# A change to a kernel

A Trainium2 kernel in raw Bass. Each change is traced through the code before it is run; then its result is given, and at the end why.

## The inputs

From the reference program:

~~~python
D_MODEL = 1024
BATCH = 1
SEQ = 512
DEPTH = 2
DEC_BATCH = 8
DEC_SEQ = 1
PAST_LEN = 2048
PAGE_SIZE = 128
N_A_LAYERS = DEPTH // 2
N_B_LAYERS = DEPTH - N_A_LAYERS
GLA_HEADS = 4
GLA_DK = D_MODEL // 2 // GLA_HEADS
GLA_DV = D_MODEL // GLA_HEADS
GLA_GATE_RANK = 16
GLA_GATE_NORM = 16.0
GLA_CHUNK = 64
MLA_HEADS = 8
MLA_Q_RANK = 3 * D_MODEL // 8
MLA_KV_RANK = D_MODEL // 4
MLA_NOPE = 64
MLA_ROPE = 32
MLA_QK = MLA_NOPE + MLA_ROPE
MLA_V = 64
ROPE_THETA = 10000.0
Q_BLOCK = 128
MOE_GROUPS = 4
MOE_EXP_PER_GROUP = 4
MOE_EXPERTS = MOE_GROUPS * MOE_EXP_PER_GROUP
MOE_TOP_K = 2
MOE_D_FF = D_MODEL // 4
NORM_EPS = 1e-6
kernel_name = 'yoco_gla_mla_hmoe_step'
F32 = jnp.float32
~~~

The reference program's inputs, by name, type and shape:

~~~text
x_prompt: float32 [1, 512, 1024]
x_sample: float32 [8, 1, 1024]
c_prompt: float32 [1, 1024]
c_sample: float32 [8, 1024]
state_gla: float32 [1, 8, 4, 128, 256]
cache_ckv: float32 [160, 128, 256]
cache_krope: float32 [160, 128, 32]
page_table: int32 [8, 16]
ada_w: float32 [2, 1024, 6144]
ada_b: float32 [2, 6144]
mix_norm: float32 [2, 1024]
ffn_norm: float32 [2, 1024]
gla_w_in: float32 [1, 1024, 3088]
gla_w_gate_up: float32 [1, 16, 512]
gla_b_gate: float32 [1, 512]
gla_out_norm: float32 [1, 256]
gla_w_out: float32 [1, 1024, 1024]
mla_w_dq: float32 [1, 1024, 384]
mla_q_lat_norm: float32 [1, 384]
mla_w_uq: float32 [1, 384, 768]
mla_q_norm: float32 [1, 96]
mla_w_out: float32 [1, 512, 1024]
kv_in_norm: float32 [1024]
kv_w_dkv: float32 [1024, 288]
kv_lat_norm: float32 [256]
kv_w_uk: float32 [256, 8, 64]
kv_w_uv: float32 [256, 8, 64]
kv_k_norm: float32 [96]
moe_w_group: float32 [2, 1024, 4]
moe_b_group: float32 [2, 4]
moe_w_router: float32 [2, 1024, 16]
moe_b_router: float32 [2, 16]
moe_w_gate: float32 [2, 16, 1024, 256]
moe_w_up: float32 [2, 16, 1024, 256]
moe_w_down: float32 [2, 16, 256, 1024]
~~~

## The kernel

This version passes the check below. Parts that the changes do not touch are left out, as marked.

~~~python
from contextlib import ExitStack, contextmanager
import numpy as np
import concourse.bass as bass
from concourse import mybir
F32 = mybir.dt.float32
I32 = mybir.dt.int32
U32 = mybir.dt.uint32
ALU = mybir.AluOpType
ACT = mybir.ActivationFunctionType
AX = mybir.AxisListType
P = 128
D = 1024
KD = D // P
NP, NS = 512, 8
T = NP + NS
HT = T // 2
QT = NP // P
EPS = 1e-6
GH, DK, DV, GR = 4, 128, 256, 16
C = 64
NC = NP // C
MH, NOPE, ROPE, MV = 8, 64, 32, 64
QK = NOPE + ROPE
QR, KVR = 384, 256
PAST, PAGE = 2048, 128
NPG = PAST // PAGE
PSL = 8
PROW = KVR + ROPE
NE, NG, NEG, FF = 16, 4, 4, 256
BIG = 1.0e30
# ... lines 31 to 33 left out
SLOTS = 4
# ... lines 35 to 39 left out
MIXN, FFNN, ADAB, GBIAS, ONORM, KVIN, QLAT, KVLAT, QNN, QNR, KNN, KNR = 0, 16, 32, 128, 132, 134, 142, 145, 147, 148, 149, 150
NVEC = 151
# ... lines 42 to 81 left out
FIRST = {}
_n = 0
for _s, _k in STAGES:
    FIRST[_s] = _n
    _n += _k
RING = {f"ada{j}": (j % SLOTS, j // SLOTS + 1) for j in range(24)}
# ... lines 88 to 97 left out
LAST_USE = {"ada20": 21, "ada21": 22, "ada22": 23, "ada23": 24}
# ... lines 99 to 101 left out
    LAST_USE[_name] = FIRST[_stage] + _k
# ... lines 103 to 109 left out
class Order:
# ... lines 111 to 116 left out
    def __call__(self, ins, sem=None, hold=True):
        sem = sem or self.own
        self.c[sem.name] = self.c.get(sem.name, 0) + 1
        ins.then_inc(sem, 1)
        if sem not in self.open:
# ... lines 122 to 124 left out
    def settle(self):
        for sem in self.open:
            self.eng.wait_ge(sem, self.value(sem))
        self.open = []
    @contextmanager
    def loop(self, trips, per):
        per = {s.name: k for s, k in per}
        start = dict(self.c)
        with self.eng.Fori(0, trips) as i:
            self.i, self.per = i, per
            yield i
            self.settle()
        self.i = None
        for name in set(self.c) | set(per):
            got = self.c.get(name, 0) - start.get(name, 0)
            assert got == per.get(name, 0), (name, got, per)
            self.c[name] = start.get(name, 0) + trips * got
def trunk_program(nc, io):
    with ExitStack() as ctx:
        def sb(name, shape, dt=F32):
            return ctx.enter_context(nc.sbuf_tensor(name, shape, dt))
        def sem(name):
            return ctx.enter_context(nc.semaphore(name))
        PS = ctx.enter_context(nc.psum_tensor("PS", [P, 8, 512], F32))
        CONST = sb("CONST", [P, NCONST])
        VEC = sb("VEC", [P, NVEC])
        WRT = sb("WRT", [P, 2, KD, NG + NE])
        BRT = sb("BRT", [P, 2, NG + NE])
        PTB = sb("PTB", [1, NS * NPG], I32)
        EPST = sb("EPST", [P, 1])
        CT = sb("CT", [P, KD, 1 + NS])
        IDX = sb("IDX", [P, NCH, NE], U32)
        HOLD = sb("HOLD", [1, 2])
        IDXO = sb("IDXO", [P, 1], U32)
        FLAG = sb("FLAG", [1, 1], I32)
        MOD = sb("MOD", [P, 2 * 6 * KD, 1 + NS])
        AM = sb("AM", [P, KD, 1 + NS])
        TS = sb("TS", [P, 2 * NS])
        RS = sb("RS", [P, 2, T])
        X = sb("X", [P, KD, T])
        H = sb("H", [P, KD, T])
        QB = sb("QB", [P, KD, T])
        O = sb("O", [P, KD, T])
        BE = sb("BE", [P, KD, T])
        VV = sb("VV", [P, 4096])
        VS = sb("VS", [NS, GH * DV])
        AT = sb("AT", [P, 1024])
        SST = sb("SST", [P, 3072])
        WB = sb("WB", [P, SLOTS, 4096])
        def ident(a=P, b=P, p=0, c=0):
            return CONST[p:p + a, ID + c:ID + c + b]
# ... lines 176 to 179 left out
        B = BE[:, 0:4, :]
        E = BE[:, 4:8, :]
        EF = E.rearrange("p a b -> p (a b)")
        HF = H[:, :, :].rearrange("p a b -> p (a b)")
        MROW = HF[0:32, 0:2048].rearrange("p (s n) -> p s n", s=SLOTS)
        MTURN = HF[:, 2048:2560].rearrange("p (s n c) -> p s n c", s=SLOTS, n=4)
# ... lines 186 to 196 stand in the diff
            return PS[0:m, 2 * s:2 * s + 2, 0:HT]
        psum_full, psum_free = sem("psum_full"), sem("psum_free")
        ring_full = [sem(f"ring_full{s}") for s in range(SLOTS)]
        consts_in, x_in, mla_consts_in = sem("consts_in"), sem("x_in"), sem("mla_consts_in")
        gate_up_in, pages_in = sem("gate_up_in"), sem("page_table_in")
        vec_order, act_order = sem("vec_order"), sem("act_order")
# ... lines 203 to 220 left out
        flag_ready = sem("flag_ready")
# ... lines 222 to 233 left out
        lat_ready, kr_ready, rope_ready = sem("lat_ready"), sem("kr_ready"), sem("rope_ready")
        sc_full, negmax_ready, exp_done, p_ready = sem("sc_full"), sem("negmax_ready"), sem("exp_done"), sem("p_ready")
# ... lines 236 to 241 stand in the diff
                                                                      sem("max_ready"), sem("max_full"),
                                                                      sem("shifted"), sem("p_exp"))
        sum_ready, sum_full, cpage_used, acc_full, acc_taken = (sem("sum_ready"), sem("sum_full"),
                                                                sem("cpage_used"), sem("acc_full"),
                                                                sem("acc_taken"))
        olat_ready, osam_full, y_ready = sem("olat_ready"), sem("osam_full"), sem("y_ready")
# ... lines 248 to 255 left out
        SCALE = float(QK) ** -0.5
# ... lines 257 to 261 left out
        QP, PR = (AT[:, 48 * i:48 * i + 48].rearrange("p (k s) -> p k s", k=6) for i in range(2))
        QL = AT[:, 96:224].rearrange("p (r s h) -> p r s h", r=2, s=NS)
        QRS = AT[0:ROPE, 224:288].rearrange("p (s h) -> p s h", s=NS)
        NEW, KRS, MX, LS, DG = AT[:, 288:352], AT[:, 352:480], AT[:, 480:544], AT[:, 544:608], AT[0:64, 608:672]
        OL = AT[:, 688:816].rearrange("p (r s h) -> p r s h", r=2, s=NS)
# ... lines 267 to 272 stand in the diff
        M1, M2, M3, X2 = (AT[:, 220 + 5 * i:225 + 5 * i] for i in range(4))
        W1, W2 = AT[:, 240:245], AT[:, 245:250]
# ... lines 275 to 292 left out
        NM, LN = TS[:, 0:2], TS[:, 2:4]
        block = ctx.enter_context(nc.Block())
        @block.sync
        def _(sp):
            sp.dma_start(CT[:, :, :], io["c"]).then_inc(consts_in, 16)
            sp.dma_start(VEC[:, :], io["vec"]).then_inc(consts_in, 16)
            def load(name, src, before=None, part=None):
                slot, use = RING[name]
                dst = WB[:, slot, :] if part is None else WB[:, slot, part[0]:part[1]]
                if before:
                    sp.wait_ge(psum_full, LAST_USE[before])
                sp.dma_start(dst, src).then_inc(ring_full[slot], 16)
            for j in range(SLOTS):
                load(f"ada{j}", io["ada"][0, j])
            sp.dma_start(X[:, :, :], io["x"]).then_inc(x_in, 16)
# ... lines 308 to 313 stand in the diff
                for s in range(SLOTS):
                    sp.wait_ge(psum_full, i * SLOTS + (s + 1 - SLOTS))
                    sp.dma_start(WB[:, s, :], io["ada"][bass.ds(i, 1), s].rearrange("a p n -> p (a n)"))\
                        .then_inc(ring_full[s], 16)
            for j, (name, before) in enumerate((("wq", "ada20"), ("wk", "ada21"), ("wv0", "ada22"), ("wv1", "ada23"),
                                                ("wr0", "wq"), ("wr1", "wk"), ("wo0", "wv0"), ("wo1", "wv1"))):
                load(name, io["gla"][j], before)
# ... lines 321 to 326 stand in the diff
                        sp.wait_ge(osam_full, 1)
                    else:
                        sp.wait_ge(psum_full, LAST_USE[before[2 + e]])
                    sp.dma_start(WB[:, 2 + e, 0:2048], dn[0, e]).then_inc(ring_full[2 + e], 16)
                with sp.Fori(1, NE // 2) as i:
                    for e in range(2):
# ... lines 333 to 336 left out
                        sp.dma_start(WB[:, 2 + e, 0:2048], dn[bass.ds(i, 1), e].rearrange("a p n -> p (a n)"))\
                            .then_inc(ring_full[2 + e], 16)
                o = ov[l]
                gun, dnn = gu.rearrange("i e p n -> (i e) p n"), dn.rearrange("i e p n -> (i e) p n")
                sp.wait_ge(flag_ready, l + 1)
                most = sp.value_load(FLAG[0:1, 0:1], min_val=0, max_val=T)
                with sp.If(most > CAP):
                    with sp.Fori(0, NE) as e:
                        for c in range(NCH - 1):
                            sp.wait_ge(o["go"], e * (NCH - 1) + (c + 1))
                            sp.dma_start(WB[:, 0, :], gun[bass.ds(e, 1)].rearrange("a p n -> p (a n)"))\
                                .then_inc(o["w_in"], 16)
                            sp.dma_start(WB[:, 2, 0:2048], dnn[bass.ds(e, 1)].rearrange("a p n -> p (a n)"))\
# ... lines 350 to 355 left out
            load("dq", io["dq"], part=(0, KD * QR))
# ... lines 357 to 362 stand in the diff
            sp.wait_ge(y_stored, 16)
            sp.wait_ge(stored, 16 * 3)
            for b in range(2):
# ... lines 366 to 372 stand in the diff
                if b >= 2:
# ... lines 374 to 387 left out
            pool.dma_start(SST[:, 0:NCONST2], io["const2"]).then_inc(mla_consts_in, 16)
            def experts(l):
                o, h = ov[l], HOLD[:, l:l + 1]
                def hold_wait(name, e, c, k):
                    pool.wait_ge(o["hold"], e * (2 * (NCH - 1)) + (2 * c + k + 1))
                    pool.wait_ge(o[name], e * (NCH - 1) + (c + 1))
                    nc.gpsimd.tensor_tensor(h, h, h, ALU.add).then_inc(o["hold"], 1)
# ... lines 395 to 405 left out
                for e in range(NE):
# ... lines 407 to 409 left out
                    pool.wait_ge(y_act, NE * l + e + 1)
                    pool.indirect_dma_start(io["outs"], bass.IndirectOffsetOnAxis(IDX[:, 0, e:e + 1], 0), YB[e % 2],
                                            None, bounds_check=2 * T - 1, oob_is_err=False)\
                        .then_inc(y_out[e % 2], 16)
                most = pool.value_load(FLAG[0:1, 0:1], min_val=0, max_val=T)
                with pool.If(most > CAP):
                    nc.gpsimd.memset(h, 0.0).then_inc(o["hold"], 1)
                    with pool.Fori(0, NE) as e:
                        for c in range(NCH - 1):
                            hold_wait("go", e, c, 0)
                            pool.indirect_dma_start(XG[0], None, io["rows"], bass.IndirectOffsetOnAxis(IDXO[:, 0:1], 0),
# ... lines 421 to 430 left out
            pool.wait_ge(lat_ready, 1)
# ... lines 432 to 457 stand in the diff
            mm = nc.tensor.matmul
            def slot_for(t):
                pe.wait_ge(psum_free, t.count())
# ... lines 461 to 463 left out
            def product(t, pairs, m=P, done=True):
# ... lines 465 to 469 left out
                last.then_inc(psum_full, 1)
# ... lines 471 to 475 left out
            with pe.Fori(0, 6) as i:
                for s in range(SLOTS):
                    pe.wait_ge(psum_free, i * SLOTS + (s + 1))
# ... lines 479 to 482 left out
                    last.then_inc(psum_full, 1)
# ... lines 484 to 503 left out
            for q in range(5):
# ... lines 505 to 510 left out
                last.then_inc(psum_full, 1)
            pe.wait_ge(decayed, 2)
            for q in range(QT):
                if q >= 2:
                    pe.wait_ge(prep_done, 2 * (q - 1))
                for h in range(GH):
                    nc.tensor.transpose(PS[:, q % 2, h * P:(h + 1) * P], QB[:, 4 + h, q * P:(q + 1) * P], ident())
                    for a in range(2):
                        sl = slice(q * P + a * C, q * P + (a + 1) * C)
# ... lines 520 to 522 left out
            for c in range(NC):
                q, lo = c // 2, C * (c % 2)
                if c == 0:
                    pe.wait_ge(prep_done, 2 * QT)
# ... lines 527 to 575 left out
            pe.wait_ge(psum_free, SLOTS + FIRST["r"] + 8)
# ... lines 577 to 581 left out
            def experts(l):
# ... lines 583 to 591 left out
                last.then_inc(psum_full, 1)
# ... lines 593 to 673 left out
                with pe.Fori(1, NE // 2) as i:
                    step(i, 0)
                    step(i, 1)
                hidden(NE // 2 - 1, 1)
                finish(NE // 2 - 1, 1)
                o = ov[l]
                most = pe.value_load(FLAG[0:1, 0:1], min_val=0, max_val=T)
                with pe.If(most > CAP):
                    for c in range(NCH - 1):
                        pe.wait_ge(o["table"], c + 1)
                        index_table(7).then_inc(o["table_full"], 1)
                    with pe.Fori(0, NE) as e:
# ... lines 686 to 727 left out
            pe.wait_ge(psum_free, SLOTS + t.n)
# ... lines 729 to 739 left out
            wukv = WB[:, RING["ukv"][0], :]
# ... lines 741 to 750 left out
            t = Turn("uv")
            for q in range(QT):
                s = slot_for(t)
                for k in range(2):
# ... lines 755 to 793 stand in the diff
                    lo = NOPE * (h % 2)
                    mm(PS[:, 3 * (h % 2), (r * 4 + h // 2) * 8:(r * 4 + h // 2) * 8 + 8],
                       wukv[lo:lo + NOPE, 2048 + (h // 2) * 256 + r * P:2048 + (h // 2) * 256 + (r + 1) * P],
                       QP[lo:lo + NOPE, h // 2, :], start=True, stop=True)
# ... lines 798 to 800 left out
            for h in range(MH):
                mm(PS[0:1, 2, h * 8:h * 8 + 8], const2(B64 + NOPE * (h % 2), 1), PR[:, h // 2, :],
                   start=True, stop=False)
# ... lines 804 to 827 stand in the diff
            mm(PS[:, 7, 0:64], const(ONE, P, 0, 64), DG, start=True, stop=True).then_inc(max_full, 1)
# ... lines 829 to 845 stand in the diff
                for r in range(2):
                    last = mm(PS[lo:lo + MV, 4, (h // 2) * 8:(h // 2) * 8 + 8],
                              wukv[:, 1024 + r * 512 + h * MV:1024 + r * 512 + (h + 1) * MV], OL[:, r, :, h],
                              start=(r == 0), stop=(r == 1))
            last.then_inc(osam_full, 1)
# ... lines 851 to 857 left out
        def _(act):
# ... lines 859 to 862 left out
            act.wait_ge(psum_free, SLOTS)
            with a.loop(6, [(mod_rows, SLOTS)]) as i:
                for s in range(SLOTS):
                    act.wait_ge(psum_full, i * SLOTS + (s + 1))
                    a(f(MROW[0:1 + NS, s, :], PS[0:1 + NS, 2 * s, :], ACT.Identity), mod_rows, hold=False)
            def rms(stage, n=1):
                t = Turn(stage)
                for j in range(n):
                    act.wait_ge(psum_full, t.count())
                    if j >= 2:
                        act.wait_ge(psum_free, SLOTS + t.n - 1)
# ... lines 874 to 878 left out
            act.wait_ge(psum_free, SLOTS + FIRST["gup"] + 4)
# ... lines 880 to 889 left out
            for n in range(8):
                act.wait_ge(psum_full, t.count())
                a(f(two(QB[:, n, :]), halves(t.slot()), ACT.Silu), silu_ready)
                t.n += 1
            def experts(l):
# ... lines 895 to 933 left out
                with a.loop(NE // 2 - 2, [(ht_ready, 2), (act_gated, 2), (y_act, 2)]) as j:
                    i = j + 2
                    step(i, 0)
                    step(i, 1)
                hidden(NE // 2 - 1, 1)
                output(NE // 2 - 1, 1)
                o = ov[l]
                most = act.value_load(FLAG[0:1, 0:1], min_val=0, max_val=T)
                with act.If(most > CAP):
                    with act.Fori(0, NE) as e:
                        for c in range(NCH - 1):
                            act.wait_ge(o["gu_full"], e * (NCH - 1) + (c + 1))
# ... lines 946 to 956 left out
                            .then_inc(pair_in[q % 2], 16)
# ... lines 958 to 977 stand in the diff
            act.wait_ge(shifted, 1)
            a(f(NEW, NEW, ACT.Exp))
            a(f(SC, SC, ACT.Exp), p_exp)
            experts(1)
        @block.vector
        def _(dve):
            v = Order(dve, vec_order)
            nv = nc.vector
            tt, ts, stt, cp, red = (nv.tensor_tensor, nv.tensor_scalar, nv.scalar_tensor_tensor, nv.tensor_copy,
                                    nv.tensor_reduce)
            def full(t):
                dve.wait_ge(psum_full, t.count())
# ... lines 990 to 1000 left out
            with v.loop(6, [(psum_free, SLOTS), (mod_turned, 4 * SLOTS)]) as i:
                for s in range(SLOTS):
                    dve.wait_ge(mod_rows, i * SLOTS + (s + 1))
# ... lines 1004 to 1016 left out
            def norm_modulate(stage, mod, gain):
# ... lines 1018 to 1024 left out
                for k in range(KD):
                    v(ts(H[:, k, 0:NP], H[:, k, 0:NP], AM[:, k, 0:1], MOD[:, mod + k, 0:1], ALU.mult, ALU.add),
                      h_ready, hold=False)
                v(tt(H[:, :, NP:T], H[:, :, NP:T], MOD[:, mod:mod + KD, 1:], ALU.add), h_ready)
            def residual(stage, mod):
                t = Turn(stage)
                for n in range(KD):
# ... lines 1032 to 1034 left out
                    v(stt(X[:, n, HT:NP], PS[:, 2 * s + 1, 0:NP - HT], g, X[:, n, HT:NP], ALU.mult, ALU.add),
                      hold=False)
# ... lines 1037 to 1060 left out
            for h in range(GH):
                v(nv.tensor_tensor_scan(E[:, h, 0:NP], const(SCAN, NP), B[:, h, 0:NP], 0.0, ALU.mult, ALU.add),
                  hold=False)
# ... lines 1064 to 1099 left out
            for b in range(NS):
# ... lines 1101 to 1104 left out
                for h in range(GH):
                    st = ST[:, b % 2, h * DV:(h + 1) * DV]
                    v(stt(st, st, B[:, h, NP + b:NP + b + 1],
                          PS[:, 2 * (b % 2) + h // 2, (h % 2) * DV:(h % 2 + 1) * DV], ALU.mult, ALU.add),
                      snew_ready, hold=False)
# ... lines 1110 to 1132 left out
            def experts(l):
# ... lines 1134 to 1162 left out
                for k in range(2):
                    v(ts(M1, CONST[:, TOK:TOK + 5], float(T * k), None, ALU.add))
                    v(tt(RK[k][:, :, 0, :], AK[k], M1.unsqueeze(2).to_broadcast([P, 5, NE]), ALU.mult))
                    v(cp(RK[k][:, :, 1, :], AK[k]))
                v(nv.memset(POS, 0.0))
                dve.wait_ge(pos_full, l + 1)
                v(cp(POS[:, 0:QT, :], PS[:, 0, 0:QT * NE].rearrange("p (q e) -> p q e", q=QT)), hold=False)
                v(cp(POS[0:NS, QT, :], PS[0:NS, 0, QT * NE:5 * NE]))
                v(red(M1[0:1, 0:1], PS[0:1, 1, 0:NE], AX.X, ALU.max))
                v(cp(FLAG[:, :], M1[0:1, 0:1]), flag_ready)
                for k in range(2):
                    v(tt(ATMP, AK[k], POS, ALU.mult))
                    v(red(PK[k], ATMP, AX.X, ALU.add))
                def one_hot_places(c, done):
                    for k in range(2):
                        v(ts(PC[k], PK[k], float(-CAP * c), None, ALU.add))
# ... lines 1179 to 1212 left out
                with v.loop(NE // 2 - 2, [(xt_ready, 2), (hid_ready, 2), (y_dve, 2)]) as j:
                    i = j + 2
                    step(i, 0)
                    step(i, 1)
                output(NE // 2 - 1, 1)
                v.settle()
                o = ov[l]
                most = dve.value_load(FLAG[0:1, 0:1], min_val=0, max_val=T)
                with dve.If(most > CAP):
                    w = Order(dve, o["table"])
                    for c in range(NCH - 1):
                        for k in range(2):
                            w(ts(PC[k], PK[k], float(-CAP * (c + 1)), None, ALU.add), more_step[l])
                            if CAP < P:
                                w(ts(M1, PC[k], float(CAP), 1024.0, ALU.is_ge, ALU.mult), more_step[l])
# ... lines 1228 to 1238 left out
                    with dve.Fori(0, NE) as e:
                        for c in range(NCH - 1):
                            n = e * (NCH - 1) + (c + 1)
                            cp(IDXO[:, :], IDX[:, c + 1, bass.ds(e, 1)]).then_inc(o["go"], 1)
                            dve.wait_ge(o["xt_full"], n)
                            cp(XT[0].rearrange("p (a k) n -> p a (k n)", a=2), PS[:, 0:2, :]).then_inc(o["xt"], 1)
# ... lines 1245 to 1247 left out
                            cp(HT_[0], PS[:, 4, 0:256]).then_inc(o["ht"], 1)
                            dve.wait_ge(o["down_full"], n)
                            cp(YB[0].rearrange("p (a n) -> p a n", a=2), PS[:, 5:7, :]).then_inc(o["y"], 1)
# ... lines 1251 to 1326 left out
            for n in range(6):
                r = normed()
                full(t)
                g, src = (KNN, O[:, n, :]) if n < 4 else (KNR, CKV[:, 2, :])
                v(stt(O[:, n, :], src, VEC[:, g:g + 1], r, ALU.mult, ALU.mult), psum_free)
            t = Turn("uv")
# ... lines 1333 to 1338 stand in the diff
                diag = PS[:, b, q * P:(q + 1) * P]
# ... lines 1340 to 1345 stand in the diff
                nk = (q + 1) * P
                if n + 1 < QT * MH:
                    if n >= 1:
                        dve.wait_ge(exp_done, n)
                    mask_max(n + 1)
                dve.wait_ge(exp_done, n + 1)
# ... lines 1352 to 1387 stand in the diff
            v(tt(SC, SC, SSQ, ALU.mult))
            SC4 = SC.rearrange("p (s g h) -> p s g h", s=NS, g=NPG)
            v(red(MX.rearrange("p (s h) -> p s h", s=NS), SC4.rearrange("p s g h -> p s h g"), AX.X, ALU.max))
# ... lines 1391 to 1400 left out
            v(red(LS.rearrange("p (s h) -> p s h", s=NS), SC4.rearrange("p s g h -> p s h g"), AX.X, ALU.add))
            v(tt(LS, LS, NEW, ALU.add), sum_ready)
# ... lines 1403 to 1419 stand in the diff
            v(cp(B[:, :, NP:T], PS[:, 4, 0:32].rearrange("p (k s) -> p k s", k=4)), attn_ready)
# ... lines 1421 to 1429 left out
def kernel(**inputs):
# ... lines 1431 to 1435 left out
    uq = w["mla_w_uq"][0].reshape(QR, MH, QK)
    uq = np.concatenate([uq[:, :, :NOPE].reshape(QR, -1), uq[:, :, NOPE:].reshape(QR, -1)], axis=1)
    dkv = w["kv_w_dkv"]
    dkv = np.concatenate([dkv[:, :KVR]] + [dkv[:, KVR:]] * 4, axis=1)
    uk, uv = w["kv_w_uk"].reshape(KVR, -1), w["kv_w_uv"].reshape(KVR, -1)
# ... lines 1441 to 1447 left out
    cache, cache_kr = w["cache_ckv"], w["cache_krope"]
    npool = cache.shape[0]
# ... lines 1450 to 1477 left out
    io, args = {}, {}
# ... lines 1479 to 1481 left out
        io[name] = nc.dram_tensor(f"in_{name}", a.shape, mybir.dt.from_np(a.dtype), kind="ExternalInput").ap()
    for name, shape in outs.items():
        io[name] = nc.dram_tensor(f"out_{name}", shape, F32, kind="ExternalOutput").ap()
# ... lines 1485 to 1492 left out
    sp = got["out_state_p"].reshape(P, GH, DV).transpose(1, 0, 2)[None, None]
# ... lines 1494 to 1496 left out
~~~

## The check

Each version is built for the chip and then run in the instruction-level simulator with its race detector on. The run must end, and the outputs must be finite and agree with the reference within bounds. A version can fail by a data race, a semaphore race, a deadlock, NaN or inf, wrong values, a read of memory that it has not written, or a refusal by the build. The simulator fills memory that was never written with NaN and refuses most reads of bytes that still belong to an earlier tile. The race detector takes semaphore waits and drains, with what follows from them, as order. Queue order serves between TensorE's matmuls and transposes, except in the row-tile case below; on another engine it does not order a compute instruction's write after an earlier compute instruction's read, whatever the distance. It also counts as data races, when nothing orders them, two engines on one PSUM bank and 32-partition quadrant, reads included; two matmuls from different row tiles of one tiling mode into one bank and quadrant; and two Pool instructions in which different Q7 cores both read or both write the same 16 partitions, the cores being counted from each operand's start partition. A wait on an engine's compute instruction covers its earlier compute instructions. Most reads of SBUF or PSUM bytes last written under another tensor's name are refused, padding included.

## Change 1, to the kernel above

~~~diff
--- before.py
+++ after.py
@@ -186,11 +186,11 @@
         V = VV[:, :].rearrange("p (t n) -> p t n", t=4)
         CKV = VV[:, 0:3 * T].rearrange("p (k t) -> p k t", k=3)
         VP = VV[:, 3 * T:3 * T + 2048].rearrange("p (k n) -> p k n", k=4)
-        KRT = VV[0:ROPE, 3 * T:3 * T + PSL * PAGE].rearrange("p (k n) -> p k n", k=PSL)
         S = SST[:, 0:1024]
         ST = SST[:, 1024:3072].rearrange("p (b n) -> p b n", b=2)
-        PG = SST[:, 0:PSL * PROW].rearrange("p (k n) -> p k n", k=PSL)
-        CN = SST[:, 0:PSL * KVR].rearrange("p (k n) -> p k n", k=PSL)
+        PG = WB[:, 1, 0:PSL * PROW].rearrange("p (k n) -> p k n", k=PSL)
+        KRT = WB[0:ROPE, 2, 0:PSL * PAGE].rearrange("p (k n) -> p k n", k=PSL)
+        CN = WB[:, 2, PSL * PAGE:PSL * (PAGE + KVR)].rearrange("p (k n) -> p k n", k=PSL)
         def two(ap):
             return ap.rearrange("p (a b) -> p a b", a=2)
         def halves(s, m=P):
@@ -236,6 +236,7 @@
         pt_full, pt_ready, pv_full, pv_done = sem("pt_full"), sem("pt_ready"), sem("pv_full"), sem("pv_done")
         qp_ready, ql_full, ql_ready = sem("qp_ready"), sem("ql_full"), sem("ql_ready")
         page_in = [sem(f"page_in{s}") for s in range(PSL)]
+        cpage_in = [sem(f"cpage_in{s}") for s in range(PSL)]
         page_used, scores_taken, kn_full, page_sq = (sem("page_used"), sem("scores_taken"), sem("kn_full"),
                                                      sem("page_sq"))
         ssq_ready, krstd_ready, max_ready, max_full, shifted, p_exp = (sem("ssq_ready"), sem("krstd_ready"),
@@ -267,6 +268,7 @@
         RLS, PNB, MC = AT[:, 816:880], AT[:, 880:944], AT[0:64, 672:673]
         SC, SSQ = HF[:, 0:1024], HF[:, 1024:2048]
         SQP = HF[:, 2048:4096].rearrange("p (b n) -> p b n", b=4)
+        ACC = HF[0:MH, 1024:3072].rearrange("p (s r n) -> p s r n", s=NS, r=2)
         LOG = AT[:, 0:100].rearrange("p (q n) -> p q n", q=5)
         GX, OHG, OH1, OH2, LE, TMP = (AT[:, 100 + 20 * i:120 + 20 * i].rearrange("p (q n) -> p q n", q=5)
                                       for i in range(6))
@@ -308,6 +310,7 @@
             sp.dma_start(CONST[:, :], io["const"]).then_inc(x_in, 16)
             sp.dma_start(WRT[:, :, :, :], io["router"]).then_inc(x_in, 16)
             sp.dma_start(BRT[:, :, :], io["router_b"].partition_broadcast(P)).then_inc(x_in, 16)
+            sp.dma_start(PTB[:, :], io["pages"]).then_inc(pages_in, 16)
             sp.dma_start(WGU, io["gate_up"]).then_inc(gate_up_in, 16)
             sp.dma_start(WG, io["gate_low"]).then_inc(gate_up_in, 16)
             with sp.Fori(1, 6) as i:
@@ -321,6 +324,8 @@
             def moe(l, before):
                 gu, dn = io["moe_gu"][l], io["moe_dn"][l]
                 for e in range(2):
+                    if l:
+                        sp.wait_ge(osam_full, 1)
                     sp.wait_ge(psum_full, LAST_USE[before[e]])
                     sp.dma_start(WB[:, e, :], gu[0, e]).then_inc(ring_full[e], 16)
                     if before[2 + e] == "ukv":
@@ -357,6 +362,26 @@
             load("uq", io["uq"], part=(0, 3 * MH * QK))
             load("ukv", io["ukv"], part=(0, 3072))
             load("mwo", io["mwo"], "dkv")
+            sp.wait_ge(pages_in, 16)
+            sp.wait_ge(psum_full, LAST_USE["uq"])
+            with sp.Fori(0, NS * NPG // PSL) as g:
+                for j in range(PSL):
+                    page = sp.value_load(PTB[0:1, bass.ds(g * PSL + j, 1)], min_val=0, max_val=io["npool"] - 1)
+                    sp.wait_ge(page_used, g * PSL + (j + 1))
+                    sp.dma_start(PG[:, j, :], io["cache_t"][bass.ds(page, 1)].rearrange("a p n -> p (a n)"))\
+                        .then_inc(page_in[j], 16)
+                    sp.dma_start(KRT[:, j, :], io["cache_kr"][bass.ds(page, 1)].rearrange("a p n -> p (a n)"))\
+                        .then_inc(page_in[j], 16)
+            for j in range(PSL):
+                page = sp.value_load(PTB[0:1, j:j + 1], min_val=0, max_val=io["npool"] - 1)
+                sp.dma_start(CN[:, j, :], io["cache"][bass.ds(page, 1)].rearrange("a p n -> p (a n)"))\
+                    .then_inc(cpage_in[j], 16)
+            with sp.Fori(1, NS * NPG // PSL) as g:
+                for j in range(PSL):
+                    page = sp.value_load(PTB[0:1, bass.ds(g * PSL + j, 1)], min_val=0, max_val=io["npool"] - 1)
+                    sp.wait_ge(cpage_used, g * PSL + (j + 1 - PSL))
+                    sp.dma_start(CN[:, j, :], io["cache"][bass.ds(page, 1)].rearrange("a p n -> p (a n)"))\
+                        .then_inc(cpage_in[j], 16)
             moe(1, ("mwo", "dq", "uq", "ukv"))
             sp.wait_ge(y_ready, 1)
             sp.dma_start(io["y"], X[:, :, :]).then_inc(y_stored, 16)
@@ -366,7 +391,6 @@
                 sp.wait_ge(st_out[b], 16 * NS // 2)
         @block.gpsimd
         def _(pool):
-            pool.dma_start(PTB[:, :], io["pages"]).then_inc(pages_in, 16)
             pool.wait_ge(exp_ready, 1)
             pool.wait_ge(state_ready, NC)
             for b in range(NS):
@@ -432,26 +456,6 @@
             pool.dma_start(io["ckv"], CKV[:, 0:2, :]).then_inc(stored, 16)
             pool.wait_ge(kr_ready, 1)
             pool.dma_start(io["kr"], CKV[0:ROPE, 2, :]).then_inc(stored, 16)
-            pool.wait_ge(pages_in, 16)
-            with pool.Fori(0, NS * NPG // PSL) as g:
-                for j in range(PSL):
-                    page = pool.value_load(PTB[0:1, bass.ds(g * PSL + j, 1)], min_val=0, max_val=io["npool"] - 1)
-                    pool.wait_ge(page_used, g * PSL + (j + 1))
-                    pool.dma_start(PG[:, j, :], io["cache_t"][bass.ds(page, 1)].rearrange("a p n -> p (a n)"))\
-                        .then_inc(page_in[j], 16)
-                    pool.dma_start(KRT[:, j, :], io["cache_kr"][bass.ds(page, 1)].rearrange("a p n -> p (a n)"))\
-                        .then_inc(page_in[j], 16)
-            pool.wait_ge(page_used, NS * NPG + PSL)
-            for j in range(PSL):
-                page = pool.value_load(PTB[0:1, j:j + 1], min_val=0, max_val=io["npool"] - 1)
-                pool.dma_start(CN[:, j, :], io["cache"][bass.ds(page, 1)].rearrange("a p n -> p (a n)"))\
-                    .then_inc(page_in[j], 16)
-            with pool.Fori(1, NS * NPG // PSL) as g:
-                for j in range(PSL):
-                    page = pool.value_load(PTB[0:1, bass.ds(g * PSL + j, 1)], min_val=0, max_val=io["npool"] - 1)
-                    pool.wait_ge(cpage_used, g * PSL + (j + 1 - PSL))
-                    pool.dma_start(CN[:, j, :], io["cache"][bass.ds(page, 1)].rearrange("a p n -> p (a n)"))\
-                        .then_inc(page_in[j], 16)
             experts(1)
         @block.tensor
         def _(pe):
@@ -755,39 +759,7 @@
                     last = mm(PS[:, 2 * s, :], CKV[:, k, q * P:(q + 1) * P],
                               wukv[:, 1024 + k * 512:1536 + k * 512], start=(k == 0), stop=(k == 1))
                 last.then_inc(psum_full, 1)
-            def scores(n):
-                q, h = n // MH, n % MH
-                nk = (q + 1) * P
-                if n == 0:
-                    pe.wait_ge(psum_free, SLOTS + FIRST["uv"] + 4)
-                if n >= 2:
-                    pe.wait_ge(exp_done, n - 1)
-                lo, lr = NOPE * (h % 2), ROPE * (h % 4)
-                mm(PS[:, n % 2, 0:nk], QB[lo:lo + NOPE, h // 2, q * P:(q + 1) * P], O[lo:lo + NOPE, h // 2, 0:nk],
-                   start=True, stop=False)
-                mm(PS[:, n % 2, 0:nk], QB[lr:lr + ROPE, 4 + h // 4, q * P:(q + 1) * P],
-                   O[lr:lr + ROPE, 4 + h // 4, 0:nk], start=False, stop=True).then_inc(sc_full, 1)
-            scores(0)
-            for n in range(QT * MH):
-                q, h = n // MH, n % MH
-                if n + 1 < QT * MH:
-                    scores(n + 1)
-                pe.wait_ge(p_ready, n + 1)
-                if n >= 2:
-                    pe.wait_ge(pt_ready, n - 1)
-                for k in range(q + 1):
-                    last = nc.tensor.transpose(PS[:, 2 + n % 2, k * P:(k + 1) * P],
-                                               EF[:, 512 * (n % 2) + k * P:512 * (n % 2) + (k + 1) * P], ident())
-                last.then_inc(pt_full, 1)
-                pe.wait_ge(pt_ready, n + 1)
-                if n >= 2:
-                    pe.wait_ge(pv_done, n - 1)
-                lo = MV * (h % 2)
-                for k in range(q + 1):
-                    last = mm(PS[lo:lo + MV, 4 + n % 2, 0:P], VP[:, k, h * MV:(h + 1) * MV],
-                              EF[:, 1024 + 512 * (n % 2) + k * P:1024 + 512 * (n % 2) + (k + 1) * P],
-                              start=(k == 0), stop=(k == q))
-                last.then_inc(pv_full, 1)
+            pe.wait_ge(psum_free, SLOTS + FIRST["uv"] + 4)
             pe.wait_ge(qp_ready, 2)
             for r in range(2):
                 for h in range(MH):
@@ -804,24 +776,55 @@
                 last = mm(PS[0:1, 2, h * 8:h * 8 + 8], const2(B32 + ROPE * (h % 4), 1), PR[:, 4 + h // 4, :],
                           start=False, stop=True)
             last.then_inc(ql_full, 1)
-            pe.wait_ge(ql_ready, 5)
-            with pe.Fori(0, NS) as i:
-                for j in range(NPG):
-                    g, sl = j // PSL, j % PSL
-                    pe.wait_ge(page_in[sl], i * 64 + (32 * g + 32))
-                    if sl == 0:
-                        pe.wait_ge(scores_taken, i * 2 + (g + 1))
-                    pe.wait_ge(page_used, i * NPG + (j + 5))
-                    out = PS[:, 4 + g, sl * 8:sl * 8 + 8]
-                    for r in range(2):
-                        mm(out, PG[:, sl, r * P:(r + 1) * P],
-                           QL[:, r, bass.ds(i, 1), :].rearrange("p a h -> p (a h)"), start=(r == 0), stop=False)
-                    mm(out, KRT[:, sl, :], QRS[:, bass.ds(i, 1), :].rearrange("p a h -> p (a h)"),
-                       start=False, stop=True)
-                    for r in range(2):
-                        last = mm(PS[:, j % 4, :], PG[:, sl, r * P:(r + 1) * P], wukv[:, r * 512:(r + 1) * 512],
-                                  start=(r == 0), stop=(r == 1))
-                    last.then_inc(kn_full, 1)
+            pe.wait_ge(ql_ready, 6)
+            def scores(n):
+                q, h = n // MH, n % MH
+                nk = (q + 1) * P
+                if n >= 2:
+                    pe.wait_ge(exp_done, n - 1)
+                lo, lr = NOPE * (h % 2), ROPE * (h % 4)
+                mm(PS[:, n % 2, 0:nk], QB[lo:lo + NOPE, h // 2, q * P:(q + 1) * P], O[lo:lo + NOPE, h // 2, 0:nk],
+                   start=True, stop=False)
+                mm(PS[:, n % 2, 0:nk], QB[lr:lr + ROPE, 4 + h // 4, q * P:(q + 1) * P],
+                   O[lr:lr + ROPE, 4 + h // 4, 0:nk], start=False, stop=True).then_inc(sc_full, 1)
+            def page_scores(g):
+                i, sl = g // NPG, g % PSL
+                pe.wait_ge(page_in[sl], 32 * (g // PSL + 1))
+                if sl == 0 and g // PSL >= 2:
+                    pe.wait_ge(scores_taken, g // PSL - 1)
+                if g >= 2:
+                    pe.wait_ge(page_sq, g - 1)
+                out = PS[:, 3 + 2 * (g // PSL % 2), 8 * sl:8 * sl + 8]
+                for r in range(2):
+                    mm(out, PG[:, sl, r * P:(r + 1) * P], QL[:, r, i, :], start=(r == 0), stop=False)
+                mm(out, KRT[:, sl, :], QRS[:, i, :], start=False, stop=True)
+                for r in range(2):
+                    last = mm(PS[:, 6 + g % 2, :], PG[:, sl, r * P:(r + 1) * P], wukv[:, r * 512:(r + 1) * 512],
+                              start=(r == 0), stop=(r == 1))
+                last.then_inc(kn_full, 1)
+            scores(0)
+            for n in range(QT * MH):
+                q, h = n // MH, n % MH
+                if n + 1 < QT * MH:
+                    scores(n + 1)
+                page_scores(4 * n)
+                page_scores(4 * n + 1)
+                pe.wait_ge(p_ready, n + 1)
+                for k in range(q + 1):
+                    last = nc.tensor.transpose(PS[:, 2, k * P:(k + 1) * P],
+                                               EF[:, 512 * (n % 2) + k * P:512 * (n % 2) + (k + 1) * P], ident())
+                last.then_inc(pt_full, 1)
+                page_scores(4 * n + 2)
+                page_scores(4 * n + 3)
+                pe.wait_ge(pt_ready, n + 1)
+                if n >= 1:
+                    pe.wait_ge(pv_done, n)
+                lo = MV * (h % 2)
+                for k in range(q + 1):
+                    last = mm(PS[lo:lo + MV, 4, 0:P], VP[:, k, h * MV:(h + 1) * MV],
+                              EF[:, 1024 + 512 * (n % 2) + k * P:1024 + 512 * (n % 2) + (k + 1) * P],
+                              start=(k == 0), stop=(k == q))
+                last.then_inc(pv_full, 1)
             pe.wait_ge(max_ready, 1)
             nc.tensor.transpose(PS[0:64, 6, 0:P], MX, ident()).then_inc(max_full, 1)
             pe.wait_ge(max_ready, 2)
@@ -829,17 +832,18 @@
             pe.wait_ge(sum_ready, 1)
             mm(PS[:, 6, 0:64], const(ONE), LS, start=True, stop=True)
             mm(PS[:, 6, 64:128], const(ONE, P, 0, 1), NEW[0:1, :], start=True, stop=True).then_inc(sum_full, 1)
-            with pe.Fori(0, NS) as i:
-                pe.wait_ge(acc_taken, i + 1)
-                for j in range(NPG):
-                    g, sl = j // PSL, j % PSL
-                    pe.wait_ge(page_in[sl], i * 32 + (16 * g + 16 + 32 * NS * NPG // PSL))
-                    for r in range(2):
-                        last = mm(PS[:, r, 0:8], CN[:, sl, r * P:(r + 1) * P], HF[:, bass.ds(i * 128 + j * 8, 8)],
-                                  start=(j == 0), stop=(j == NPG - 1), skip_group_check=True)
-                    last.then_inc(cpage_used, 1)
-                pe.wait_ge(cpage_used, i * NPG + NPG)
-                pe.sem_inc(acc_full, 1)
+            for g in range(NS * NPG):
+                i, j, sl = g // NPG, g % NPG, g % PSL
+                pe.wait_ge(cpage_in[sl], 16 * (g // PSL + 1))
+                last = mm(PS[0:MH, i // 2, (i % 2) * KVR:(i % 2 + 1) * KVR], HF[:, g * MH:(g + 1) * MH], CN[:, sl, :],
+                          start=(j == 0), stop=(j == NPG - 1))
+                last.then_inc(cpage_used, 1)
+            for i in range(NS):
+                pe.wait_ge(acc_taken, i // 2 + 1)
+                for r in range(2):
+                    last = nc.tensor.transpose(PS[:, 5, r * 64 + i * MH:r * 64 + (i + 1) * MH], ACC[:, i, r, :],
+                                               ident(MH, MH))
+            last.then_inc(acc_full, 1)
             pe.wait_ge(olat_ready, 1)
             for h in range(MH):
                 lo = MV * (h % 2)
@@ -958,20 +962,25 @@
             experts(0)
             for stage, n in (("kvnorm", 1), ("ckvnorm", 1), ("norm2", 1), ("cqnorm", 1), ("qss", 6), ("kss", 6)):
                 rms(stage, n)
-            for n in range(QT * MH):
+            def probs(n):
                 nk = (n // MH + 1) * P
                 act.wait_ge(negmax_ready, n + 1)
                 if n >= 2:
                     act.wait_ge(pt_full, n - 1)
                 a(f(EF[:, 512 * (n % 2):512 * (n % 2) + nk], PS[:, n % 2, 0:nk], ACT.Exp, bias=NM[:, n % 2:n % 2 + 1],
-                    scale=SCALE, accum_out=LN[:, n % 2:n % 2 + 1]), exp_done)
-            with a.loop(NS, [(act_order, NPG), (page_sq, NPG)]) as i:
-                for j in range(NPG):
-                    act.wait_ge(kn_full, i * NPG + (j + 1))
-                    act.wait_ge(page_used, i * NPG + (j + 5))
-                    a(f(SQP[:, j % 4, :], PS[:, j % 4, :], ACT.Square), hold=False)
-                    a(f(RS[:, 0, 0:ROPE], PG[:, j % PSL, KVR:PROW], ACT.Square,
-                        accum_out=KRS[:, bass.ds(i * NPG + j, 1)]), page_sq)
+                    scale=SCALE, accum_out=LN[:, n % 2:n % 2 + 1]), exp_done, hold=False)
+            def page_squares(g):
+                act.wait_ge(kn_full, g + 1)
+                act.wait_ge(page_used, g + 5)
+                a(f(RS[:, 0, 0:ROPE], PG[:, g % PSL, KVR:PROW], ACT.Square, accum_out=KRS[:, g:g + 1]))
+                a(f(SQP[:, g % 4, :], PS[:, 6 + g % 2, :], ACT.Square), page_sq, hold=False)
+            probs(0)
+            for n in range(QT * MH):
+                if n + 1 < QT * MH:
+                    probs(n + 1)
+                for g in range(4 * n, 4 * n + 4):
+                    page_squares(g)
+            a.settle()
             act.wait_ge(ssq_ready, 1)
             a(f(SSQ, SSQ, ACT.Ln, bias=EPST[:, 0:1], scale=1.0 / QK))
             a(f(SSQ, SSQ, ACT.Exp, scale=-0.5), krstd_ready)
@@ -1333,6 +1342,20 @@
             for q in range(QT):
                 s = full(t)
                 v(cp(VP[:, q, :], PS[:, 2 * s, :]), psum_free)
+            v(ts(QP[:, 0:4, :], QB[:, 0:4, NP:T], VEC[:, KNN:KNN + 1], None, ALU.mult), hold=False)
+            v(ts(QP[:, 4:6, :], QB[:, 4:6, NP:T], VEC[:, KNR:KNR + 1], None, ALU.mult), qp_ready)
+            v(stt(PR, QB[:, 0:6, NP:T], SCALE * QK, O[:, 0:6, NP:T], ALU.mult, ALU.mult), qp_ready)
+            v(nv.memset(NEW, -BIG))
+            dve.wait_ge(ql_full, 1)
+            for r in range(2):
+                for u in range(2):
+                    v(ts(QL[:, r, :, u:MH:2], PS[:, 3 * u, r * 32:(r + 1) * 32].rearrange("p (h s) -> p s h", h=4),
+                         SCALE, None, ALU.mult), ql_ready)
+            v(ts(QRS, PS[0:ROPE, 1, 0:64].rearrange("p (h s) -> p s h", h=MH), SCALE, None, ALU.mult), ql_ready)
+            v(cp(NEW[0:1, :].rearrange("p (s h) -> p s h", s=NS), PS[0:1, 2, 0:64].rearrange("p (h s) -> p s h", h=MH)),
+              ql_ready)
+            for n in range(PSL):
+                v(cp(TS[:, n:n + 1], EPST[:, :]), page_used)
             def mask_max(n):
                 q, b = n // MH, n % 2
                 dve.wait_ge(sc_full, n + 1)
@@ -1340,6 +1363,15 @@
                 v(tt(diag, diag, const2(CAUS), ALU.add))
                 v(red(NM[:, b:b + 1], PS[:, b, 0:(q + 1) * P], AX.X, ALU.max))
                 v(ts(NM[:, b:b + 1], NM[:, b:b + 1], -SCALE, None, ALU.mult), negmax_ready)
+            def page_sums(g):
+                dve.wait_ge(page_sq, g + 1)
+                v(red(SSQ[:, g * MH:(g + 1) * MH], SQP[:, g % 4, :].rearrange("p (h d) -> p h d", h=MH),
+                      AX.X, ALU.add), page_used, hold=False)
+                if g % PSL == PSL - 1:
+                    m = g // PSL
+                    dve.wait_ge(kn_full, g + 1)
+                    v(cp(SC[:, m * 64:(m + 1) * 64], PS[:, 3 + 2 * (m % 2), 0:PSL * MH]), scores_taken,
+                      hold=False)
             mask_max(0)
             for n in range(QT * MH):
                 q, h, b = n // MH, n % MH, n % 2
@@ -1352,36 +1384,18 @@
                 v(nv.reciprocal(LN[:, b:b + 1], LN[:, b:b + 1]))
                 pb = EF[:, 512 * b:512 * b + nk]
                 v(ts(pb, pb, LN[:, b:b + 1], None, ALU.mult), p_ready)
+                page_sums(4 * n)
                 dve.wait_ge(pt_full, n + 1)
                 if n >= 2:
                     dve.wait_ge(pv_full, n - 1)
-                v(cp(EF[:, 1024 + 512 * b:1024 + 512 * b + nk], PS[:, 2 + b, 0:nk]), pt_ready)
+                v(cp(EF[:, 1024 + 512 * b:1024 + 512 * b + nk], PS[:, 2, 0:nk]), pt_ready)
+                page_sums(4 * n + 1)
+                page_sums(4 * n + 2)
                 dve.wait_ge(pv_full, n + 1)
                 lo = MV * (h % 2)
-                v(cp(B[lo:lo + MV, h // 2, q * P:(q + 1) * P], PS[lo:lo + MV, 4 + b, 0:P]), pv_done)
-            v(ts(QP[:, 0:4, :], QB[:, 0:4, NP:T], VEC[:, KNN:KNN + 1], None, ALU.mult), hold=False)
-            v(ts(QP[:, 4:6, :], QB[:, 4:6, NP:T], VEC[:, KNR:KNR + 1], None, ALU.mult), qp_ready)
-            v(stt(PR, QB[:, 0:6, NP:T], SCALE * QK, O[:, 0:6, NP:T], ALU.mult, ALU.mult), qp_ready)
-            v(nv.memset(NEW, -BIG))
-            dve.wait_ge(ql_full, 1)
-            for r in range(2):
-                for u in range(2):
-                    v(ts(QL[:, r, :, u:MH:2], PS[:, 3 * u, r * 32:(r + 1) * 32].rearrange("p (h s) -> p s h", h=4),
-                         SCALE, None, ALU.mult), ql_ready)
-            v(ts(QRS, PS[0:ROPE, 1, 0:64].rearrange("p (h s) -> p s h", h=MH), SCALE, None, ALU.mult), ql_ready)
-            v(cp(NEW[0:1, :].rearrange("p (s h) -> p s h", s=NS), PS[0:1, 2, 0:64].rearrange("p (h s) -> p s h", h=MH)))
-            for n in range(2):
-                v(cp(TS[:, n:n + 1], EPST[:, :]), scores_taken)
-            for n in range(PSL):
-                v(cp(TS[:, n:n + 1], EPST[:, :]), page_used)
-            with v.loop(NS, [(page_used, NPG), (scores_taken, 2)]) as i:
-                for j in range(NPG):
-                    dve.wait_ge(page_sq, i * NPG + (j + 1))
-                    v(red(SSQ[:, bass.ds(i * 128 + j * 8, 8)], SQP[:, j % 4, :].rearrange("p (h d) -> p h d", h=MH),
-                          AX.X, ALU.add), page_used)
-                    if j % PSL == PSL - 1:
-                        g = j // PSL
-                        v(cp(SC[:, bass.ds(i * 128 + g * 64, 64)], PS[:, 4 + g, 0:64]), scores_taken)
+                v(cp(B[lo:lo + MV, h // 2, q * P:(q + 1) * P], PS[lo:lo + MV, 4, 0:P]), pv_done)
+                page_sums(4 * n + 3)
+            v.settle()
             v(tt(SSQ.rearrange("p (n h) -> p n h", h=MH), SSQ.rearrange("p (n h) -> p n h", h=MH),
                  KRS.unsqueeze(2).to_broadcast([P, NS * NPG, MH]), ALU.add), ssq_ready)
             dve.wait_ge(krstd_ready, 1)
@@ -1403,17 +1417,15 @@
             dve.wait_ge(sum_full, 1)
             v(nv.reciprocal(RLS, PS[:, 6, 0:64]))
             v(cp(PNB, PS[:, 6, 64:128]))
-            v(cp(TS[:, 0:1], EPST[:, :]), acc_taken)
-            with v.loop(NS, [(vec_order, 1), (acc_taken, 1)]) as i:
-                dve.wait_ge(acc_full, i + 1)
-                for r in range(2):
-                    v(cp(OL[:, r, bass.ds(i, 1), :].rearrange("p a h -> p (a h)"), PS[:, r, 0:8]),
-                      acc_taken if r else None)
+            for i in range(0, NS, 2):
+                dve.wait_ge(cpage_used, NPG * (i + 2))
+                v(cp(ACC[:, i:i + 2, :, :].rearrange("p s r n -> p (s r n)"), PS[0:MH, i // 2, :]), acc_taken)
+            dve.wait_ge(acc_full, 1)
             P3 = PNB.rearrange("p (s h) -> p s h", s=NS)
             M3X = MX.rearrange("p (s h) -> p s h", s=NS)
             for r in range(2):
                 v(tt(M3X, P3, CKV[:, r, NP:T].unsqueeze(2).to_broadcast([P, NS, MH]), ALU.mult))
-                v(tt(OL[:, r, :, :], OL[:, r, :, :], M3X, ALU.add))
+                v(tt(OL[:, r, :, :], PS[:, 5, r * 64:(r + 1) * 64].rearrange("p (s h) -> p s h", s=NS), M3X, ALU.add))
                 v(tt(OL[:, r, :, :], OL[:, r, :, :], RLS.rearrange("p (s h) -> p s h", s=NS), ALU.mult),
                   olat_ready if r else None)
             dve.wait_ge(osam_full, 1)
~~~

### Trace

1. The hunks, in order.
 - Views: PG moves to WB slot 1, columns 0:2304. KRT moves to slot 2, 0:1024, and CN to slot 2, 1024:3072.
 - Semaphores: eight `cpage_in` are added.
 - `ACC`: HF[0:8, 1024:3072].
 - sync: the PTB load, page loads and CN loads arrive. `moe(1)` gains `osam_full` waits.
 - gpsimd: the same loads leave.
 - tensor: the ql block goes first. Page products interleave with attention in banks 3/5 and 6/7, transposes use bank 2 and pv bank 4. The latent sum is transposed into `[8, 256]` rows in banks 0-3, then turned in bank 5.
 - scalar: `probs` runs one head ahead, with four `page_squares` per head.
 - vector: ql work moves forward, `page_sums` interleaves, and `ACC` copies replace the OL loop.

2. Does PG or KRT land on live weights? `moe(1, ("mwo", "dq", "uq", "ukv"))` gives slots 0 to 3 in order. Sync waits `psum_full` at `LAST_USE["uq"]`, then `page_used`, whose first increments follow the "uv" copies. dq and uq are finished by then, and ukv in slot 3 is untouched. SST keeps const2 alive, which `mask_max` (CAUS) now needs while pages stream. VP at VV 1560:3608 no longer meets KRT. Moving the views is therefore necessary and consistent.

3. Page slot counts. Eight TS copies bring `page_used` to 8. Page G waits for G+1, so page 8 waits for 9, the sum of page 0; page 127 waits for 128, the sum of page 119. That sum follows `page_sq`, which follows `kn_full`, so the PE reads of PG and KRT and the ACT read of PG are all covered. In `page_squares` the PG read comes before the instruction that increments `page_sq`. Two DMAs share `page_in[j]`, but PE waits for 32·(g//8+1), both in full, and the next pair is issued only after that use. No partial count can satisfy the wait.

4. SQP and banks 6/7. ACT waits `page_used` g+5: for g=4 that is 9, page 0 summed, the same SQP slot. PE at g=2 waits `page_sq` 1 before rewriting bank 6. At g=127 it waits for 126, page 125 squared, bank 7. Both hold.

5. Banks 3/5. Group m uses bank 3+2(m%2). The wait is `scores_taken` m-1 from m=2: m=2 needs 1, m=15 needs 14. DVE copies group m after `kn_full` 8m+8, while PE may write only the other bank. Do the `start=True` flags hurt neighbouring columns? The Trainium skill's PSUM page says `first_mm` clears bits over the bank, not data; each page's eight-column group is closed before the next begins, so its values stay.

6. Attention banks. Transposes n write bank 2 after PE waited `pt_ready` n in the previous trip, so the DVE copy n-1 is done. pv n writes bank 4 after `pv_done` n. Scores n writes bank n%2 after `exp_done` n-1, which is exp n-2. The ql block used banks 0 to 3; `ql_ready` totals 4+1+1 = 6 and PE waits for 6, with the NEW copy from bank 2 as the sixth. Clean.

7. Is there a cycle? Trip n=0: PE issues scores 0, scores 1, pages 0 and 1, then waits `p_ready` 1. DVE does mask_max(0); ACT probs(0); DVE mask_max(1), which needs scores 1, already issued. DVE then waits `exp_done` 1, normalises and raises `p_ready` 1. ACT does probs(1) and squares 0 and 1, then waits `kn_full` 3. DVE sums page 0. PE transposes and issues page 2 (`page_sq` 1) and page 3 (`page_sq` 2). DVE copies and sums pages 1 and 2, while PE does pv 0, waiting for `pt_ready` 1.
 Middle trip n=10: PE page 40 needs `page_sq` 39, and page 41 needs 40, both raised in ACT's trip 9. Page 42 needs `page_sq` 41. ACT reaches square 40 after probs(11), which needs `negmax_ready` 12 and `pt_full` 10. DVE gives the former at the start of trip 10, after page 39's sum; the latter is from PE's trip 9. Square 40 needs `page_used` 45, page 36 summed in DVE trip 9. Square 43 needs page 39. Page 43 reuses the slot of page 35. At n=31 there is no scores(32) or probs(32), and the same order ends at page 127. No cycle is formed.

8. EF, NM and LN. ACT rewrites EF[512b] and LN[b] for n after `pt_full` n-1, which followed DVE's `p_ready` for n-2. DVE rewrites NM for n+1 after `exp_done` n. `probs` has `hold=False`, but these waits order its writes, and `a.settle()` stands at the end. Whether `hold` settles every open semaphore is in lines 122-124, left out; `settle` itself loops over all of them.

9. SBUF aliases. SC, SSQ and SQP lie in H. Their writers run after the "uv" stage through `ql_ready`, when H's projections have been consumed. RS[:, 0, 0:32] is written by ACT after `kn_full`, later than the DVE reads of RS in the norms. TS columns 0:8 are written before NM by the same engine, with holds, and ACT writes LN only after `negmax_ready`. AT names for QP, PR and the rest are used earlier than before; attention uses EF, VP, O, QB, B and TS, not AT.

10. CN stream. Initial loads follow the page loop and hit slot 2, 1024:3072, apart from KRT. Page G waits `cpage_used` G-7: page 8 waits 1, page 127 waits 120. PE waits `cpage_in[sl]` 16·(g//8+1). The separate semaphores mean a CN load issued while late pages are still being multiplied cannot satisfy a `page_in` wait.

11. Latent sum. lhsT is HF[:, 8g:8g+8] (K=128 tokens, M=8) and rhs is CN[:, sl, :] (N=256), giving heads by latent. SC columns are m·64+8·sl = 8g, so they match. Samples 2k and 2k+1 share bank k in disjoint halves, and the first group is stopped before the second starts. DVE waits `cpage_used` 32, 64, 96, 128, when PE has left that bank; at 128 it goes on only to bank 5. p is ready because PE passed `sum_ready`.

12. ACC at HF 1024:3072 overlays SSQ and SQP. The last SSQ read is `v(tt(SC, SC, SSQ, ALU.mult))`, held, earlier on DVE; SQP was drained at `v.settle()`. PE's latent-sum matmuls read only HF 0:1024. PE waits `acc_taken` i//2+1, at most 4, and DVE raises exactly 4. Transpose input [8,128] with an 8x8 identity gives [128,8] at column r·64+8i, matching the `(s h)` view. `acc_full` 1 on the last transpose covers the earlier ones, since matmuls complete in order by the TensorE page. The `tt` into OL has one PSUM input, which is legal.

13. `moe(1)`: slots 0 and 1 wait `osam_full`, and slot 2's load follows the first of those waits in queue order, so PG and CN are no longer read. `osam_full` depends only on PE, DVE and the CN loads already issued by sync. No cycle.

14. Pool. After the two stores it enters `experts(1)` early. Its first waits are in lines 395-405, left out; the printed scatter waits `y_act` NE·l+e+1. PTB is now loaded and read by sync after `pages_in` 16, with no remaining Pool reader.

15. No printed line yields a fault. The riskiest access is ACC over SSQ/SQP with the regrouped banks 0-3; it is closed by `dve.wait_ge(cpage_used, NPG * (i + 2))` and the earlier `v.settle()`. The residual risk is Pool's early entry and the unseen body of `Order`. The forecast is a pass.

Verdict before the run: it passes the check (chance of passing: 84 in 100).

### Result

The version failed with a data race.

~~~text
RaceCondition: Single-core race (core 0)
WRITE(FLAG) without proper synchronization with prior op READ(FLAG) which is Pool_sequencer instruction #118, but this WRITE is only synchronized with Pool_sequencer instructions through #117.
Prior Instruction I-1050 :  PL TensorLoad out=[R[Pool_tmp_load_FLAG_1049]] in=[dt.int32@FLAG_set:[[1, 1], [1, 1]]] 
Current Instruction I-9371 : DVE TensorCopy wait:S[vec_order]>=293 out=[dt.int32@FLAG_set:[[1, 1], [1, 1]]] in=[dt.float32@AT_set+220:[[1024, 1], [1, 1]]]  update:S[flag_ready]++1
~~~

## Trying a fix

The message sets the DVE write of FLAG, `v(cp(FLAG[:, :], M1[0:1, 0:1]), flag_ready)`, against Pool sequencer read #118; DVE is ordered only through #117. I-9371 must be the write of `experts(1)`. I-1050 must be Pool's `value_load` of `experts(0)`: the load of `experts(1)` follows `y_act` waits past 16, which need that layer's routing. Before the change Pool then issued the page loads, and `page_in`, `kn_full`, `page_sq` carried its progress to DVE. Change 1 moved those loads to sync, cutting that path. A repair can supply an edge from a later Pool event to DVE before `experts(1)`. The ckv and kr stores follow the read in Pool's queue and raise `stored`; waiting for its full 48 supplies this and also closes the CKV reads, without moving the loads back. IDX reads end with earlier scatters, likely covered through #117.

~~~diff
--- before.py
+++ after.py
@@ -1430,4 +1430,5 @@
                   olat_ready if r else None)
             dve.wait_ge(osam_full, 1)
+            dve.wait_ge(stored, 16 * 3)
             v(cp(B[:, :, NP:T], PS[:, 4, 0:32].rearrange("p (k s) -> p k s", k=4)), attn_ready)
             residual("mout", 64)
~~~

DVE now passes only after both latent stores complete, so Pool's earlier FLAG read is ordered before the write. Sync already waits for the same total of 48. The third increment is likely the prefill state store, which must precede the const2 load over S; `lat_ready` and `kr_ready` come before attention, so no cycle is expected. The remaining risks are a third store that comes later, and a further hazard in `experts(1)` that this race hid. Chance of passing: 84 in 100.

The patched version passed the check.

The patched version passed, so the added wait closes the FLAG race and completes; it was not run on a chip. It cures the fault and keeps the page loads on sync. It asks slightly more than the read needs: DVE waits for completed stores, and does so before `attn_ready`, while the read only has to come before the write of `FLAG`. Calling the third store the prefill state store, and placing `lat_ready` and `kr_ready` before attention, guessed at left-out lines. No run shows that the CKV reads needed closing.

## Why change 1 failed

The rule that decides the case is the check's: only waits and drains, with what follows from them, order two engines. `FLAG[0:1, 0:1]` is one word used by both layers, and before the change nothing but the path through the page loads is seen in the printed lines to protect it. Of Pool's printed work left between the two `experts` calls, the stores raise only `stored`, which in the printed lines sync alone awaited, at the very end.

The Trainium skill's overview calls unsynchronised access a real hazard. A late Pool could take layer 1's count for layer 0's `If(most > CAP)` and branch apart from the other engines. Much DVE work lies between, so whether a chip would meet it is unclear; not run.

The trace in hindsight. Step 14 went wrong. It noted that Pool "enters `experts(1)` early" and that PTB has "no remaining Pool reader", then stopped. It assumed that a removed issuing block took only its own transfers with it, and never listed what its `page_in` increments had ordered for DVE. Step 15 named the early entry as a residual risk without tracing it; its claim that no printed line yields a fault, its choice of ACC as the riskiest access and the forecast of a pass were wrong.

The printed code was enough to raise the suspicion, though parts of Pool's code are left out: `FLAG` is `[1, 1]`, `flag_ready` is awaited at `l + 1`, so it is written once per layer, and Pool reads it after the scatters. Outside the conditional overflow block, the only signal that the printed lines show Pool raising between that load and `experts(1)` is `stored`, which no printed DVE line of the failing version awaits. Sync also reads the word, but its later weight and page loads still lead to DVE.

Step 13 also went wrong in saying that `osam_full` depends only on PE, DVE and the CN loads: PE waits for `exp_done`, which ACT raises, earlier in its queue. No cycle follows from that, as the passing run shows.

The counts in steps 3, 4, 5, 7, 10 and 12 recount correctly. The patched version leaves those lines as they were and passes.

To carry over. When work that raises signals moves from one engine to another, list every buffer that the old engine read or wrote before the moved block and that a different engine later writes, or reads after such a write. Check that waits or drains, directly or through other engines, still order the two accesses.
